# A change to a kernel

A Trainium2 kernel in raw Bass. Each change is traced through the code before it is run; then its result is given, and at the end why.

## The inputs

From the reference program:

~~~python
D_MODEL = 1024
BATCH = 1
SEQ = 256
DEPTH = 2
M_HEADS = 4
M_HEAD_DIM = 128
M_WIDTH = M_HEADS * M_HEAD_DIM
M_CONV = 4
M_CHUNK = 128
M_INIT = -1e30
ROPE_DIM = 64
ROPE_THETA = 10000.0
S_HEADS = 8
S_HEAD_DIM = ROPE_DIM
S_WIDTH = S_HEADS * S_HEAD_DIM
S_KV_RANK = 256
IDX_HEADS = 4
IDX_DIM = ROPE_DIM
IDX_TOPK_MAX = 256
S_QBLOCK = 64
DA_HEADS = 4
DA_HEAD_DIM = ROPE_DIM
DA_V_DIM = 2 * DA_HEAD_DIM
DA_WIDTH = DA_HEADS * DA_V_DIM
DA_QBLOCK = 128
N_BRANCH = 3
BRANCH_WIDTH = 512
FF_DIM = ((8 * D_MODEL + 3 * 256 - 1) // (3 * 256)) * 256
EPS = 1e-6
_SEG_SIZES = (
    2 * M_WIDTH,
    M_WIDTH,
    M_WIDTH,
    2 * M_HEADS,
    S_WIDTH,
    S_KV_RANK,
    IDX_HEADS * IDX_DIM,
    IDX_DIM,
    IDX_HEADS,
    2 * DA_HEADS * DA_HEAD_DIM,
    2 * DA_HEADS * DA_HEAD_DIM,
    DA_WIDTH,
    N_BRANCH * D_MODEL,
)
IN_COLS = sum(_SEG_SIZES)
RET_HEADS = 4
RET_QK_DIM = D_MODEL // RET_HEADS
RET_V_DIM = 2 * RET_QK_DIM
RET_V_TOTAL = RET_HEADS * RET_V_DIM
def setup_inputs(seed=0):
    out = dict(first_inputs(seed))
    for name, value in second_inputs(seed + 1).items():
        if name != "x":
            out[name + "_2"] = value
    return out
def setup_inputs(seed=0):
    import zlib
    import numpy as np
    out = dict(_drawn_inputs(seed))
    spreads = {}
    factors = {'b_gate': 2.691,
     'dsa_kv_norm_g': 3.349,
     'dsa_q_norm_g': 3.19,
     'dsa_k_norm_g': 8.0,
     'norm_ffn0_2': 3.4,
     'norm_final_2': 22.844,
     'norm_mix0_2': 4.488,
     'norm_mix1_2': 8.0,
     'norm_ffn1_2': 64.0}
    for name, (base, spread) in spreads.items():
        noise = np.random.default_rng([zlib.crc32(name.encode()), seed]).standard_normal(out[name].shape)
        drawn = base * np.exp(spread * noise) if base else spread * noise
        out[name] = __import__('jax').numpy.asarray(drawn.astype(out[name].dtype))
    for name, factor in factors.items():
        out[name] = (out[name] * factor).astype(out[name].dtype)
    return out
~~~

## The kernel

This version passes the check below. Parts that the changes do not touch are left out, as marked.

~~~python
import math
from contextlib import ExitStack
import numpy as np
import concourse.bass as bass
from concourse import mybir
F32 = mybir.dt.float32
F32R = mybir.dt.float32r
I32 = mybir.dt.int32
ALU = mybir.AluOpType
ACT = mybir.ActivationFunctionType
AX = mybir.AxisListType
P = 128
D = 1024
KT = D // P
SEQ = 256
TT = SEQ // P
# ... lines 17 to 31 left out
RH = 4
D_FF = 3584
NE = 8
# ... lines 35 to 44 left out
EXPERT_SPLIT = NE * 6 * GROUPS
# ... lines 46 to 51 left out
K_ONE = K_UT + P
K_IOTA = K_ONE + P
K_TRI = K_IOTA + 256
K_COLS = K_TRI + NE * NE
K_COSR, K_SINR, K_DECAY = 0, 256, 512
K2_COLS = K_DECAY + RH * 384
# ... lines 58 to 63 left out
        self.name, self.sem = name, sem
        self.marked, self.seen = 0, {}
    def tick(self, n=1):
        self.marked += n
        return n
class Engine:
    def __init__(self, eng, name, points):
        self.eng, self.name = eng, name
        self.points, self.at_point = points, {}
    def next(self, sig, n=1):
        sig.seen[self.name] = sig.seen.get(self.name, 0) + n
        return sig.seen[self.name]
    def latest(self, sig):
        return sig.marked
# ... lines 78 to 84 stand in the diff
            return ctx.enter_context(nc.sbuf_tensor(name, shape, dt))
        def signal(name):
            return Signal(name, ctx.enter_context(nc.semaphore(name)))
        const = sb("const", [P, K_COLS])
        gcol = sb("gcol", [P, G_ROWS])
        qk_gain = sb("qk_gain", [P, 4, DEPTH, HD])
        gateb = sb("gateb", [M_HEADS, DEPTH * 2])
        bias_parts = sb("bias_parts", [P, HALF], F32R)
        bias_row = sb("bias_row", [P, DEPTH * 6], F32R)
        w_rt = sb("w_rt", [P, KT, NE])
        x = sb("x_resid", [P, TT, D])
        with ExitStack() as room:
            ring_low = room.enter_context(nc.sbuf_tensor("ring_low", [P, RING, UNIT], F32R))
        ring = sb("ring", [P, RING, UNIT])
        iqT = sb("iqT", [P, 2, SEQ])
        ikT = sb("ikT", [P, SEQ])
        ckvT = sb("ckvT", [P, 2, SEQ])
        with ExitStack() as room:
            ybuf_tmp_high = room.enter_context(nc.sbuf_tensor("ybuf_tmp_high", [P, 3 * 4 * SEQ + 4 * HALF], F32R))
        ybuf = sb("ybuf", [P, 3 * 4 * SEQ])
        yT = ybuf[:, :].rearrange("p (b f t) -> p b f t", b=3, f=4)
        table2 = ybuf[:, 0:K2_COLS]
        fin_g = ybuf[:, K2_COLS:K2_COLS + D]
        tmp = sb("tmp", [P, 4, HALF])
        msel = sb("msel", [P, 384])
        rowf = ybuf[0:M_HEADS, :].rearrange("p (r t) -> p r t", t=SEQ)
        ROW_KEY, ROW_MAX, ROW_FLOOR, ROW_I, ROW_F, ROW_SUM, ROW_LOG, ROW_ONE = 0, 1, 2, 4, 5, 6, 7, 8
        xsum = sb("xsum", [P, 4, TT])
        xhalf = sb("xhalf", [P, 2, TT])
        hsum = sb("hsum", [P, 4, 80])
        kA, kB, kY = 0, 50, 66
        nmax = sb("nmax", [P, 16])
        psum_row = sb("psum_row", [P, 3, 16])
        floor = sb("floor", [P, 5, 8])
        lam = sb("lam", [P, 4, 2 * DEPTH])
        dgain = sb("dgain", [P, DEPTH])
        iw = sb("iw", [P, TT, IDX_HEADS])
        idx = sb("idx", [P, 384])
        work = sb("work", [P, 384])
        cz = sb("causal2", [P, SEQ])
        top8 = sb("top8", [P, 8])
        rt = sb("rt", [P, 12, TT, NE])
        cmp = sb("cmp", [P, 2, NE * NE])
# ... lines 128 to 133 stand in the diff
            xnT_low = oT_high[:, KT:2 * KT, :]
        xs = sb("xs", [P, TT, D])
        xnT = sb("xnT", [P, KT, SEQ])
        kv = xs
        with ExitStack() as mixers:
            def mx(name, shape):
                return mixers.enter_context(nc.sbuf_tensor(name, shape, F32))
# ... lines 141 to 153 left out
        with ExitStack() as ffns:
            def fx(name, shape, dt=F32R):
                return ffns.enter_context(nc.sbuf_tensor(name, shape, dt))
# ... lines 157 to 164 left out
        def overlay(name, skip, shape, dt=F32):
            with ExitStack() as room:
                if skip:
                    room.enter_context(nc.sbuf_tensor(name + "_skip", [P, skip // 4], F32))
                return room.enter_context(nc.sbuf_tensor(name, shape, dt))
# ... lines 170 to 173 left out
        rw = overlay("ret_weights", 16 * K, [P, RH, 384])
        rg = overlay("ret_gate", 56 * K, [P, RH, TT, HALF])
# ... lines 176 to 192 left out
        bank = [ctx.enter_context(nc.psum_tensor(f"bank{i}", [P, HALF], F32)) for i in range(8)]
# ... lines 194 to 196 left out
        ident = const[:, K_ID:K_ID + P]
        ones = const[:, K_ONE:K_ONE + P]
        rq = xs[:, :, :].rearrange("p s (k t) -> p (s k) t", t=SEQ)
        rk = xnT
        pick = table2[:, 0:512].rearrange("p (t s) -> p t s", t=TT)
        pickg = table2[:, 512:1024].rearrange("p (t s) -> p t s", t=TT)
# ... lines 203 to 208 stand in the diff
        x_loaded = signal("x_loaded")
        tables_loaded = signal("tables_loaded")
        rows_loaded = signal("gain_rows_loaded")
        params = signal("params_loaded")
        bias_high = signal("gate_bias_high")
        bias_made = signal("gate_bias_parts")
        stored = signal("stored")
        used = signal("weights_used")
        for_act = signal("bank_for_act")
        for_dve = signal("bank_for_dve")
        act_freed = signal("act_emptied")
        dve_freed = signal("dve_emptied")
# ... lines 221 to 236 left out
        xs_act = signal("xs_by_act")
# ... lines 238 to 253 left out
        lam_act = signal("lambda_exps")
        ret_dve = signal("retention_rotated")
        rets_dve = signal("retention_scaled")
        y_high = signal("conv2_out_high")
        y_low = signal("conv2_out_low")
        mask_dve = signal("routing_mask")
# ... lines 260 to 265 stand in the diff
        act_banks, dve_banks, points, unit_read, split_read = [], [], {}, [], []
        unit_of_half, half_read, half_free = [], [], []
        unit_of_column, column_read, column_free = [], [], []
        def unit_k(w, col, n, kh):
            return w[kh * HALF:(kh + 1) * HALF, col:col + n].rearrange("(k p) c -> p k c", p=P)
        def unit_r(w, r):
# ... lines 272 to 312 left out
        block = ctx.enter_context(nc.Block())
        @block.tensor
        def _(eng):
            pe = Engine(eng, "pe", points)
# ... lines 317 to 321 left out
            last = {}
# ... lines 323 to 331 left out
            def take_split(shape):
                issued[0] += 1
                n_split[0] += 1
                unit_of_split.append(issued[0] - 1)
                unit_read.append((low_made, n_split[0]))
# ... lines 337 to 341 left out
            def take_half(j, by_column):
# ... lines 343 to 346 left out
                unit_of_half.append((issued[0] - 1, j, by_column))
                if len(half_free) <= h:
                    half_free.append(half_read[h - HALVES])
                if j == 1:
                    unit_read.append((half_low, h + 1))
                eng.wait_ge(half_low.sem, h + 1)
                return place_half(h, by_column)
            def take_column(shape):
# ... lines 355 to 358 left out
                column_free.append([column_read[j] for j in before] + place_free.pop(i, []))
                k, width = shape
                unit_of_column.append((n, k * width))
# ... lines 362 to 364 left out
            def half_done(ins=None, sig=None):
                if ins is not None:
                    ins.then_inc(used.sem, used.tick())
                half_read.append((sig or used, (sig or used).marked))
            def free_bank(b):
                for sig, token in last.pop(b, []):
                    eng.wait_ge(sig.sem, token)
            def fill(pool):
                i = turn.get(pool, 0)
                turn[pool] = i + 1
                b = pool[i % len(pool)]
                free_bank(b)
                return b
            def hand(ins, b, who):
                sig, banks = (for_act, act_banks) if who == "act" else (for_dve, dve_banks)
                ins.then_inc(sig.sem, sig.tick())
                banks.append(b)
                last[b] = [(act_freed if who == "act" else dve_freed, sig.marked)]
            ALL = tuple(range(8))
            LOW = (0, 1, 2, 3)
# ... lines 385 to 387 left out
            def point(name):
                points.setdefault(name, []).append(
                    {act_freed.name: for_act.marked, dve_freed.name: for_dve.marked})
# ... lines 391 to 416 left out
            def norm_transposes(late=False, idle=(0, 0)):
                filler(idle[0], LOW)
                if not late:
                    eng.wait_ge(xs_act.sem, pe.next(xs_act))
                    eng.wait_ge(xs_dve.sem, pe.next(xs_dve))
                src = x if late else xs
                for kp in range(4):
                    if late and kp % 2 == 0:
                        eng.wait_ge(dve_freed.sem, half_added[kp // 2])
# ... lines 426 to 428 left out
            def give_low(b):
                last[b].append((x_low, x_low.marked + x_low.tick()))
                low_banks.append(b)
# ... lines 432 to 436 left out
            def input_split():
                filler(5, LOW)
                eng.wait_ge(xs_act.sem, pe.next(xs_act))
# ... lines 440 to 443 left out
            def turn_residual(h):
                eng.wait_ge(dve_freed.sem, half_added[h])
# ... lines 446 to 477 left out
            def to_x_split(lhs, ntile, ready, name="out"):
                bs = [fill(ALL) for _ in range(4)]
# ... lines 480 to 507 left out
            def xnT_wait():
                point("xnT")
                eng.wait_ge(act_freed.sem, pe.point("xnT", act_freed))
                eng.wait_ge(dve_freed.sem, pe.point("xnT", dve_freed))
# ... lines 512 to 577 left out
            def tiles(body, big):
                if big is None:
                    body(1)
                else:
                    with eng.If(big):
                        body(1)
                return body(0)
# ... lines 585 to 610 left out
            def turn_hidden(n, big=None):
                eng.wait_ge(dve_freed.sem, pe.point("up", dve_freed))
# ... lines 613 to 670 left out
            def layer(li):
# ... lines 672 to 699 left out
                eng.wait_ge(dve_freed.sem, pe.point("ckvT", dve_freed))
# ... lines 701 to 783 left out
                for j in range(6):
                    tt, _, hs = score_bank(j)
# ... lines 786 to 801 left out
                eng.wait_ge(dve_freed.sem, pe.point("dsa", dve_freed))
# ... lines 803 to 853 left out
            def mlstm_weights():
# ... lines 855 to 864 left out
                for h in range(4):
# ... lines 866 to 869 left out
                    b = fill(ALL)
# ... lines 871 to 873 left out
                    hand(ins, b, "dve")
                    point("weights")
            def mlstm_values():
                eng.wait_ge(act_freed.sem, pe.point("v", act_freed))
                for h in range(4):
                    eng.wait_ge(dve_freed.sem, pe.point("weights", dve_freed))
                    b = fill(ALL)
# ... lines 881 to 883 left out
                    hand(ins, b, "dve")
# ... lines 885 to 888 left out
            for _ in range(8):
# ... lines 890 to 892 left out
            for h in range(RH):
                b = fill(ALL)
# ... lines 895 to 898 left out
                hand(ins, b, "dve")
                point("ret_w")
            for _ in range(3):
# ... lines 902 to 906 left out
            for h in range(RH):
                eng.wait_ge(dve_freed.sem, pe.point("ret_w", dve_freed))
                b = fill(ALL)
                ins = mm(bank[b][:, :], rw[:, h, 0:P], rv[:, 0, h * HALF:(h + 1) * HALF], True, True)
                hand(ins, b, "act")
                b = fill(ALL)
                mm(bank[b][:, :], rw[:, h, P:SEQ], rv[:, 0, h * HALF:(h + 1) * HALF], True, False)
                ins = mm(bank[b][:, :], rw[:, h, SEQ:384], rv[:, 1, h * HALF:(h + 1) * HALF], False, True)
                hand(ins, b, "act")
            point("ret_o")
            def turn_o(h):
                eng.wait_ge(rets_dve.sem, pe.next(rets_dve))
                for fp in (2 * h, 2 * h + 1):
                    transposes(lambda i: rv[:, i % 2, (2 * fp + i // 2) * P:(2 * fp + i // 2 + 1) * P], 4, "act")
                    point("input")
                    give_low(last_bank[0])
            for h in range(1, RH):
# ... lines 924 to 926 left out
            o_at = x_low.marked - 2 * (RH - 1) + 1
            def o_ready(k):
                if k == 4:
                    turn_o(RH - 1)
                    point("o turned")
# ... lines 932 to 937 left out
            for part, who in (("C", "act"), ("h", "dve"), ("B", "dve")):
                for _ in range(4):
# ... lines 940 to 948 left out
            b = fill(ALL)
            for tt in range(TT):
                for k in range(KT):
                    ins = mm(bank[b][:, tt * NE:(tt + 1) * NE], xn_tile(k, tt), w_rt[:, k, :], k == 0, k == KT - 1)
            hand(ins, b, "dve")
            eng.wait_ge(mask_dve.sem, pe.next(mask_dve))
            b = fill(ALL)
            m = [rt[:, R_MASK, tt, :] for tt in range(TT)]
            ut = const[:, K_UT:K_UT + P]
# ... lines 958 to 962 left out
            hand(ins, b, "dve")
            point("slots")
            eng.wait_ge(dve_freed.sem, pe.point("slots", dve_freed))
            def tokens(e):
                return eng.value_load(cnt[0:1, e:e + 1], min_val=0, max_val=SEQ)
            def gather(big):
                eng.wait_ge(pick_dve.sem, pe.next(pick_dve))
                for pair in ((0, 1), (2, 3)):
                    bs = [fill(LOW) for _ in pair]
                    def half(s):
                        last_of = []
                        for b, kp in zip(bs, pair):
                            for j in range(2):
                                for tt in range(TT):
                                    k = 2 * kp + j
                                    ins = mm(bank[b][:, j * SEQ + s * P:j * SEQ + (s + 1) * P],
                                             xs[:, tt, k * P:(k + 1) * P], pick[:, tt, s * P:(s + 1) * P],
                                             tt == 0, tt == 1)
                            last_of.append(ins)
                        return last_of
                    for b, ins in zip(bs, tiles(half, big)):
# ... lines 984 to 990 stand in the diff
                        ins = nc.tensor.transpose(bank[b][:, s * SEQ + tt * P:s * SEQ + (tt + 1) * P],
                                                  pickg[:, tt, s * P:(s + 1) * P], ident)
                hand(ins, b, "act")
# ... lines 994 to 1000 stand in the diff
                    b, tt, h = out
                    return mm(bank[b][:, :], putT[:, s, tt * P:(tt + 1) * P], ysb[:, s, h * HALF:(h + 1) * HALF], **kw)
                with eng.If(big):
                    for out in outs:
                        product(1, out, first=True, final=False)
                        product(0, out, first=False, final=True).then_inc(for_dve.sem, 1)
                with eng.Else():
                    for out in outs:
                        hand(product(0, out, first=True, final=True), out[0], "dve")
                        if ends:
                            point("x")
# ... lines 1012 to 1024 stand in the diff
                    if i == GROUPS - 1:
                        before_last(HALF, HALF, big)
                    else:
                        if i:
# ... lines 1029 to 1042 stand in the diff
        @block.scalar
        def _(eng):
            act = Engine(eng, "act", points)
            nth = [0]
            points_x = [False]
            def A(out, in_, func, **kw):
                return nc.scalar.activation(out, in_, func, **kw)
            def take():
                eng.wait_ge(for_act.sem, act.next(for_act))
# ... lines 1052 to 1060 left out
            def evac_features(gain, dst, pairs):
                for kp in pairs:
                    b = take()
                    for j in range(2):
                        k = 2 * kp + j
# ... lines 1066 to 1068 left out
            BY_TILE = ((0, 0), (0, 1), (1, 0), (1, 1))
            BY_HALF = ((0, 0), (1, 0), (0, 1), (1, 1))
            def square(order):
                for tt, h in order:
                    if points_x[0]:
                        eng.wait_ge(dve_freed.sem, act.point("x", dve_freed))
                    c = slice(h * HALF, (h + 1) * HALF)
                    unread = tmp[:, 2 * h + tt, :] if order is BY_HALF else xs[:, tt, c]
# ... lines 1077 to 1082 left out
            def highs(gain, dst=parts, pairs=range(4)):
                for kp in pairs:
                    b = take()
                    for j in range(2):
                        k = 2 * kp + j
# ... lines 1088 to 1091 left out
            def half_highs(count):
                for _ in range(count):
# ... lines 1094 to 1102 left out
            def column_highs(count):
                for _ in range(count):
# ... lines 1105 to 1115 left out
            def norm(gain, evacuate=None, order=BY_TILE):
                norm_root(order)
                eng.wait_ge(rstd_dve.sem, act.next(rstd_dve))
                A(xs[:, 1, :], x[:, 1, :], ACT.Copy, scale=xsum[:, 3, 1:2]).then_inc(xs_act.sem, xs_act.tick())
# ... lines 1120 to 1124 left out
            def expert_high(units, first=dense_splits):
                for _ in range(units):
# ... lines 1127 to 1143 left out
            def ffn_act(groups, gain, first):
                ups = [group_units(i, groups)[0] for i in range(len(groups))]
                downs = [n // 256 for _, n in groups]
# ... lines 1147 to 1166 left out
            def experts_act():
                for e in range(NE):
                    for i in range(GROUPS):
                        expert_high(2)
                        gated(HALF)
                        if i + 1 < GROUPS:
# ... lines 1173 to 1180 stand in the diff
                        expert_high(3)
                    bs = [take() for _ in range(4)]
                    for i, b in enumerate(bs):
                        h = i % 2
                        A(ysb[:, 1 - i // 2, h * HALF:(h + 1) * HALF], b[:, :],
                          ACT.Copy).then_inc(act_freed.sem, act_freed.tick())
            def layer(li):
                norm(G_MIX + 8 * li, order=BY_TILE[2:] + BY_TILE[:2] if li else BY_TILE)
                eng.wait_ge(act_freed.sem, act.point("xnT", act_freed))
                eng.wait_ge(dve_freed.sem, act.point("xnT", dve_freed))
# ... lines 1191 to 1208 left out
                def turned_heads(first):
                    for w in (first, first + 1):
                        for half in range(2):
                            copy(hT4[:, w, 2 * half:2 * half + 2, :].rearrange("p f t -> p (f t)"))
                def exps(highs_at=None):
                    for j in range(6):
# ... lines 1215 to 1218 left out
                        for i, h in enumerate(hs):
# ... lines 1220 to 1242 left out
                eng.wait_ge(act_step.sem, act.latest(act_step))
# ... lines 1244 to 1264 left out
                eng.wait_ge(dve_freed.sem, act.point("floor", dve_freed))
                A(floor[:, 1, :], floor[:, 0, :], ACT.Exp).then_inc(floor_act.sem, floor_act.tick())
                for h in range(M_HEADS):
                    eng.wait_ge(dve_freed.sem, act.point("exponents", dve_freed))
                    for s, c in enumerate((slice(0, SEQ), slice(SEQ, 384))):
# ... lines 1270 to 1291 left out
                for half in range(2):
                    b = take()
                    ins = A(yT[:, 2, 2 * half:2 * half + 2, :].rearrange("p f t -> p (f t)"), b[:, :], ACT.Copy,
# ... lines 1295 to 1337 left out
            for h in range(RH):
                bs = [take(), take()]
# ... lines 1340 to 1343 left out
                eng.wait_ge(act_freed.sem, act.latest(act_freed))
# ... lines 1345 to 1364 left out
            for c in range(4):
                half_highs(2)
                eng.wait_ge(dve_freed.sem, act.point("conv2 B", dve_freed))
# ... lines 1368 to 1377 left out
            ins.then_inc(xs_act.sem, xs_act.tick())
            expert_high(1)
            eng.wait_ge(diff2_dve.sem, act.next(diff2_dve))
            A(rt2[:, 3, :], rt2[:, 2, :], ACT.Exp).then_inc(exp2_act.sem, exp2_act.tick())
# ... lines 1382 to 1386 left out
        def _(eng):
# ... lines 1388 to 1394 left out
            def then(ins):
                ins.then_inc(dve_step.sem, dve_step.tick())
                eng.wait_ge(dve_step.sem, dve.latest(dve_step))
            def emptied(ins):
                ins.then_inc(dve_freed.sem, dve_freed.tick())
                eng.wait_ge(dve_freed.sem, dve.latest(dve_freed))
            def bc(ap, n):
                return ap.unsqueeze(len(ap.shape)).broadcast_to([*ap.shape, n])
            def mean_squares(o, i, n):
                V.tensor_scalar(o, i, 1.0 / n, EPS, ALU.mult, ALU.add).then_inc(mean_sq.sem, mean_sq.tick())
# ... lines 1405 to 1407 left out
            def norm_inverse():
                eng.wait_ge(squares.sem, dve.next(squares))
                then(V.tensor_tensor(xsum[:, 0, :], xhalf[:, 0, :], xhalf[:, 1, :], ALU.add))
                mean_squares(xsum[:, 1, :], xsum[:, 0, :], D)
                ins = inverse_root(xsum, slice(0, TT))
                ins.then_inc(rstd_dve.sem, rstd_dve.tick())
                eng.wait_ge(rstd_dve.sem, dve.latest(rstd_dve))
            def evac_features(gain):
                for kp in (1, 3):
                    b = take()
                    for j in range(2):
                        k = 2 * kp + j
# ... lines 1420 to 1424 left out
                    ins.then_inc(dve_freed.sem, dve_freed.tick())
            BY_TILE = ((0, 0), (0, 1), (1, 0), (1, 1))
            BY_HALF = ((0, 0), (1, 0), (0, 1), (1, 1))
            def norm(gain, evacuate=None):
                norm_inverse()
                V.tensor_scalar(xs[:, 0, :], x[:, 0, :], xsum[:, 3, 0:1], None,
                                ALU.mult).then_inc(xs_dve.sem, xs_dve.tick())
                (evacuate or evac_features)(gain)
            def lows(gain, dst=parts, pairs=range(4)):
                for kp in pairs:
                    eng.wait_ge(act_freed.sem, dve.point("input", act_freed))
                    b = bank[low_banks[nth_low[0]]]
                    nth_low[0] += 1
                    for j in range(2):
                        k = 2 * kp + j
# ... lines 1440 to 1443 left out
            def weights_low(units):
                for _ in range(units):
# ... lines 1446 to 1452 left out
            def half_lows(count):
                for _ in range(count):
# ... lines 1455 to 1465 left out
            def turned_low(kp):
                eng.wait_ge(act_freed.sem, dve.point("input", act_freed))
                b = bank[low_banks[nth_low[0]]]
                nth_low[0] += 1
                high, low = (merged_parts[i][:, 2 * kp:2 * kp + 2, :].rearrange("p f t -> p (f t)") for i in range(2))
                V.tensor_tensor(low, b[:, :], high.bitcast(F32), ALU.subtract).then_inc(x_low.sem, 1)
            def add_to_x(order=BY_TILE):
                for tt, h in order:
                    b = take()
                    o = x[:, tt, h * HALF:(h + 1) * HALF]
                    ins = V.tensor_tensor(o, b[:, :], o, ALU.add)
                    ins.then_inc(dve_freed.sem, dve_freed.tick())
                eng.wait_ge(dve_freed.sem, dve.latest(dve_freed))
            def to_ffn(gain, units=0):
                for h in range(2):
                    add_to_x(BY_HALF[2 * h:2 * h + 2])
                    weights_low(units if h else 0)
                    lows(gain, pairs=(2 * h, 2 * h + 1))
            def hidden_product(n, normed=True):
                eng.wait_ge(act_freed.sem, dve.point("gate", act_freed))
                for tt in (1, 0):
# ... lines 1487 to 1492 left out
                    ins.then_inc(dve_freed.sem, dve_freed.tick())
            def hidden_lows(n, late):
                eng.wait_ge(act_freed.sem, dve.point("turned", act_freed))
# ... lines 1496 to 1501 left out
            def ffn_dve(groups, ready=1):
                for i in range(len(groups) + 1):
                    up, dn = group_units(i, groups)
                    if i == 0:
                        weights_low(2 * up + 1 - ready)
                    else:
                        weights_low((up or dn) - (1 if i < 2 else 0))
                        hidden_lows(groups[i - 1][1], i == len(groups))
                        if up:
# ... lines 1511 to 1530 stand in the diff
                        lows(G_FFN1)
                        weights_low(3)
                add_to_x()
            def heads_sum(src, n_heads, width, o):
                sq = tmp[:, 0, 0:n_heads * width].rearrange("p (h d) -> p h d", h=n_heads)
                then(V.tensor_tensor(sq, src, src, ALU.mult))
                then(V.tensor_reduce(o, sq, AX.X, ALU.add))
            def heads(ap, h):
                return ap.rearrange("p (h d) -> p h d", h=h)
            def rope(src, nh, tt, inverse, gain, dst=None, done=None):
# ... lines 1541 to 1543 left out
                if inverse is not None:
                    then(V.tensor_tensor(a, v, bc(inverse, HD), ALU.mult))
                    then(V.tensor_tensor(a, a, gain.unsqueeze(1).broadcast_to([P, nh, HD]), ALU.mult))
                    v = a
                c2 = const[:, K_C2 + tt * HD:K_C2 + (tt + 1) * HD].unsqueeze(1).broadcast_to([P, nh, HD])
                s2 = const[:, K_S2 + tt * HD:K_S2 + (tt + 1) * HD].unsqueeze(1).broadcast_to([P, nh, HD])
# ... lines 1550 to 1553 left out
                ins = V.tensor_tensor(heads(src, nh) if dst is None else dst, a, t, ALU.add)
                sig = done or dve_step
                ins.then_inc(sig.sem, sig.tick())
                eng.wait_ge(sig.sem, dve.latest(sig))
            def setup():
                eng.wait_ge(params.sem, 16 * PARAMS)
                V.tensor_tensor(bias_row[:, :], ident[:, 0:DEPTH * 6], ident[:, 32:32 + DEPTH * 6], ALU.add)
                then(V.tensor_scalar(bias_parts[:, :], const[:, 0:HALF], 0.0, None, ALU.mult))
# ... lines 1562 to 1566 left out
                eng.wait_ge(setup_dve.sem, dve.latest(setup_dve))
# ... lines 1568 to 1570 left out
                V.tensor_reduce(lam[:, 0, :], prod, AX.X, ALU.add).then_inc(lam_dve.sem, lam_dve.tick())
                eng.wait_ge(lam_dve.sem, dve.latest(lam_dve))
# ... lines 1573 to 1583 left out
                then(V.tensor_copy(cz[:, P:SEQ], const[:, K_DIAG:K_DIAG + P]))
            def mlstm_rows(li):
                b = take()
                for g, r in enumerate((ROW_I, ROW_F)):
                    ins = V.tensor_scalar(rowf[:, r, :], b[0:4, g * SEQ:(g + 1) * SEQ],
                                          gateb[:, 2 * li + g:2 * li + g + 1], None, ALU.add)
# ... lines 1590 to 1593 left out
            def mlstm_scans():
# ... lines 1595 to 1598 left out
                then(V.tensor_tensor_scan(total, one, f, 0.0, ALU.mult, ALU.add))
# ... lines 1600 to 1603 left out
                eng.wait_ge(row_dve.sem, dve.latest(row_dve))
            nth_column = [0]
            def column_lows(count):
                for _ in range(count):
# ... lines 1608 to 1619 left out
            def convolve(li):
                for f in range(KT):
# ... lines 1622 to 1629 left out
                    then(V.tensor_scalar(o, cpad[:, f, 0:SEQ], w[0], gcol[:, G_CB + li * KT + f:G_CB + li * KT + f + 1],
                                         ALU.mult, ALU.add))
                    for j in range(1, 4):
                        ins = V.scalar_tensor_tensor(o, cpad[:, f, j:j + SEQ], w[j], o, ALU.mult, ALU.add)
# ... lines 1634 to 1645 left out
            def mlstm_weights():
                b = take()
                V.tensor_copy(floor[:, 0:5:4, :],
                              b[:, 0:16].rearrange("p (a c) -> p a c", a=2)).then_inc(dve_freed.sem, dve_freed.tick())
                for h in range(M_HEADS):
# ... lines 1651 to 1653 left out
                    ins.then_inc(dve_freed.sem, dve_freed.tick())
# ... lines 1655 to 1658 left out
                    ins.then_inc(dve_freed.sem, dve_freed.tick())
# ... lines 1660 to 1709 left out
            def scores(mask):
                for j in range(6):
# ... lines 1712 to 1720 left out
                    eng.wait_ge(score_dve.sem, dve.latest(score_dve))
            def layer(li):
# ... lines 1723 to 1759 left out
                ins.then_inc(dve_freed.sem, dve_freed.tick())
# ... lines 1761 to 1795 left out
                for tt in range(TT):
# ... lines 1797 to 1799 left out
                    ins.then_inc(dve_freed.sem, dve_freed.tick())
# ... lines 1801 to 1847 left out
                for tt in range(TT):
                    b = take()
                    V.tensor_copy(yb[:, tt, :], b[:, :]).then_inc(dve_freed.sem, dve_freed.tick())
                eng.wait_ge(dve_freed.sem, dve.latest(dve_freed))
# ... lines 1852 to 1876 left out
            for i in range(8):
# ... lines 1878 to 1886 left out
                o = (rq, rk)[i // RH]
                f = 2 * (i % RH)
                V.tensor_tensor(o[:, f, :], u[0], u[1], ALU.subtract)
                V.tensor_tensor(o[:, f + 1, :], u[2], u[3], ALU.add).then_inc(ret_dve.sem, ret_dve.tick())
                eng.wait_ge(ret_dve.sem, dve.latest(ret_dve))
                half_lows(1)
            half_lows(4)
            for h in range(RH):
                b = take()
                d = table2[:, K_DECAY + h * 384:K_DECAY + (h + 1) * 384]
                ins = V.tensor_tensor(rw[:, h, :], b[:, 0:384], d, ALU.mult)
                ins.then_inc(dve_freed.sem, dve_freed.tick())
# ... lines 1899 to 1909 left out
            def o_lows(h):
                for fp in (2 * h, 2 * h + 1):
                    eng.wait_ge(act_freed.sem, dve.point("input", act_freed))
# ... lines 1913 to 1918 left out
            for h in range(1, RH):
# ... lines 1920 to 1922 left out
            gate_o(RH - 1)
            half_lows(4)
            o_lows(RH - 1)
# ... lines 1926 to 1930 left out
            add_to_x(BY_TILE[2:] + BY_TILE[:2])
            norm(G_MIX1, input_lows)
            half_lows(8)
            for c in range(4):
# ... lines 1935 to 1937 left out
                pair = slice(2 * c, 2 * c + 2)
                emptied(V.tensor_tensor(cu[:, pair, :], b[:, :].rearrange("p (f t) -> p f t", f=2), cC[:, pair, :],
                                        ALU.mult))
                for f in (2 * c, 2 * c + 1):
                    w = [gcol[:, G_CW2 + j * KT + f:G_CW2 + j * KT + f + 1] for j in range(3)]
                    then(V.tensor_scalar(cC[:, f, :], cu[:, f, :], w[2], None, ALU.mult))
                    for j in (1, 0):
                        o = cC[:, f, 2 - j:SEQ]
                        then(V.scalar_tensor_tensor(o, cu[:, f, 0:SEQ - 2 + j], w[j], o, ALU.mult, ALU.add))
                half_lows(1)
            for c in range(4):
                pair = slice(2 * c, 2 * c + 2)
                b = take()
                V.tensor_tensor(cC[:, pair, :], b[:, :].rearrange("p (f t) -> p f t", f=2), cC[:, pair, :],
                                ALU.mult).then_inc(dve_freed.sem, dve_freed.tick())
                eng.wait_ge(dve_freed.sem, dve.latest(dve_freed))
                half_lows(2)
                eng.wait_ge(y_high.sem, c + 1)
                V.tensor_tensor(yparts[:, 1, pair, :], cC[:, pair, :], yparts[:, 0, pair, :].bitcast(F32),
# ... lines 1957 to 1959 left out
            add_to_x(BY_HALF)
# ... lines 1961 to 1963 left out
            r = [rt[:, i, :, :] for i in range(12)]
            emptied(V.tensor_copy(r[R_LOGIT], b[:, 0:16].rearrange("p (t e) -> p t e", t=TT)))
            tri = const[:, K_TRI:K_TRI + NE * NE].rearrange("p (a b) -> p a b", a=NE)
            for tt in range(TT):
                l = rt[:, R_LOGIT, tt, :]
                other = l.unsqueeze(1).broadcast_to([P, NE, NE])
                mine = bc(l, NE)
                c0, c1 = (cmp[:, i, :].rearrange("p (a b) -> p a b", a=NE) for i in range(2))
                V.tensor_tensor(c0, other, mine, ALU.is_gt)
                then(V.tensor_tensor(c1, other, mine, ALU.is_equal))
                then(V.tensor_tensor(c1, c1, tri, ALU.mult))
                then(V.tensor_tensor(c0, c0, c1, ALU.add))
                then(V.tensor_reduce(rt[:, R_RANK, tt, :], c0, AX.X, ALU.add))
            V.tensor_scalar(r[R_M0], r[R_RANK], 0.0, None, ALU.is_equal)
            V.tensor_scalar(r[R_M1], r[R_RANK], 1.0, None, ALU.is_equal)
            V.tensor_scalar(r[R_MASK], r[R_RANK], 2.0, None, ALU.is_lt).then_inc(mask_dve.sem, mask_dve.tick())
            eng.wait_ge(mask_dve.sem, dve.latest(mask_dve))
            for i, m in enumerate((R_M0, R_M1)):
                then(V.tensor_tensor(r[R_TMP], r[m], r[R_LOGIT], ALU.mult))
                then(V.tensor_reduce(rt2[:, i, :], r[R_TMP], AX.X, ALU.add))
            then(V.tensor_tensor(rt2[:, 2, :], rt2[:, 1, :], rt2[:, 0, :], ALU.subtract))
            V.tensor_tensor(rt2[:, 2, :], rt2[:, 2, :], xsum[:, 3, :], ALU.mult).then_inc(diff2_dve.sem, diff2_dve.tick())
            eng.wait_ge(exp2_act.sem, dve.next(exp2_act))
            then(V.tensor_scalar(rt2[:, 4, :], rt2[:, 3, :], 1.0, None, ALU.add))
            then(V.reciprocal(rt2[:, 4, :], rt2[:, 4, :]))
            then(V.tensor_tensor(rt2[:, 5, :], rt2[:, 3, :], rt2[:, 4, :], ALU.mult))
            then(V.tensor_tensor(r[R_GATE], r[R_M0], bc(rt2[:, 4, :], NE), ALU.mult))
            then(V.tensor_tensor(r[R_TMP], r[R_M1], bc(rt2[:, 5, :], NE), ALU.mult))
            then(V.tensor_tensor(r[R_GATE], r[R_GATE], r[R_TMP], ALU.add))
            then(V.tensor_scalar(r[R_TMP], r[R_MASK], -1000.0, 1000.0, ALU.mult, ALU.add))
            b = take()
            V.memset(route[:, :, :, NE:NE + 1], 0.0)
            V.memset(cnt[:, NE:NE + 1], 0)
            V.tensor_copy(cnt[:, 0:NE], b[:, 16:24])
            V.tensor_copy(route[:, 1, :, 0:NE], r[R_GATE])
# ... lines 1999 to 2011 stand in the diff
            norm_inverse()
# ... lines 2013 to 2018 stand in the diff
            n = 0
            def load(dst, src, sig):
                eng.dma_start(dst, src).then_inc(sig.sem, sig.tick(16))
            def parameters():
                load(qk_gain[:, :, :, :], a["head_gains"].partition_broadcast(P), params)
                load(lamv[:, :, :, :], a["diff_lambda"].partition_broadcast(P), params)
# ... lines 2025 to 2031 left out
            load(const[:, :], a["tables"], tables_loaded)
# ... lines 2033 to 2092 left out
            eng.dma_start(table2, a["tables2"]).then_inc(late.sem, late.tick(16))
# ... lines 2094 to 2099 left out
            for col in (D, 2 * D, 0):
                pairs_of(a["conv_w_in_2"], col, 4)
            rows_of(a["conv_w_out_2"], 4)
            for e in range(NE):
                for i in range(GROUPS + 1):
                    if i < GROUPS:
                        for name in ("moe_w_gate_2", "moe_w_up_2"):
                            for kh in range(2):
                                stream(a[name][e, i, kh], (1, UNIT))
# ... lines 2109 to 2114 stand in the diff
def tables():
    t = np.zeros((P, K_COLS), np.float32)
    t2 = np.zeros((P, K2_COLS), np.float32)
    f = np.float32
    pos = np.arange(SEQ, dtype=f)
    inv = (1.0 / np.power(f(10000.0), np.arange(0, HD, 2, dtype=f) / f(HD))).astype(f)
    ang = (pos[:, None] * inv[None, :]).astype(f)
    c, s = np.cos(ang), np.sin(ang)
    for tt in range(TT):
# ... lines 2124 to 2129 left out
    row, col = np.arange(P)[:, None], np.arange(P)[None, :]
    for h in range(RH):
# ... lines 2132 to 2137 left out
    t[:, K_DIAG:K_DIAG + P] = np.where(col <= row, 0.0, NEG)
    t[:, K_CMT:K_CMT + P] = np.where(row <= col, 0.0, NEG)
    t[:, K_CMT + SEQ:K_CMT + 384] = t[:, K_CMT:K_CMT + P]
    t[:, K_UT:K_UT + P] = row < col
    t[:, K_ONE:K_ONE + P] = 1.0
    t[:, K_IOTA:K_IOTA + SEQ] = np.arange(SEQ)
    e = np.arange(NE)
# ... lines 2145 to 2152 left out
def kernel(**inputs):
# ... lines 2154 to 2161 left out
    arrays["tables"], arrays["tables2"] = tables()
    for name in ("moe_w_gate_2", "moe_w_up_2"):
        w = arrays[name].reshape(NE, 2, 4, P, GROUPS, HALF).transpose(0, 4, 1, 3, 2, 5)
        arrays[name] = np.ascontiguousarray(w).reshape(NE, GROUPS, 2, P, UNIT)
    w = arrays["moe_w_down_2"].reshape(NE, 2 * GROUPS, 2, P, D).transpose(0, 1, 3, 2, 4)
    arrays["moe_w_down_2"] = np.ascontiguousarray(w).reshape(NE, 2 * GROUPS, P, UNIT)
# ... lines 2168 to 2173 stand in the diff
~~~

## The check

Each version is built for the chip and then run in the instruction-level simulator with its race detector on. The run must end, and the outputs must be finite and agree with the reference within bounds. A version can fail by a data race, a semaphore race, a deadlock, NaN or inf, wrong values, a read of memory that it has not written, or a refusal by the build. The simulator fills memory that was never written with NaN and refuses most reads of bytes that still belong to an earlier tile.

## Change 1, to the kernel above

~~~diff
--- before.py
+++ after.py
@@ -78,7 +78,7 @@
     def point(self, name, sig):
         i = self.at_point[name, sig.name] = self.at_point.get((name, sig.name), -1) + 1
         return self.points[name][i][sig.name]
-def build(nc, a, out):
+def build(nc, a, out, token_rows, expert_rows):
     ctx = ExitStack()
     with ctx:
         def sb(name, shape, dt=F32):
@@ -128,6 +128,7 @@
         rt2 = sb("rt2", [P, 6, TT])
         cnt = sb("cnt", [P, NE + 1], I32)
         route = sb("route", [P, 2, TT, NE + 1])
+        row_at = sb("row_at", [P, 4 * TT], I32)
         with ExitStack() as room:
             oT_high = room.enter_context(nc.sbuf_tensor("oT_high", [P, 2 * KT, SEQ], F32R))
             xs_low = oT_high[:, 0:KT, :]
@@ -203,6 +204,9 @@
         putT = ckvT
         ysb = xnT[:, :, :].rearrange("p (s k) t -> p s (k t)", s=2)
         R_LOGIT, R_RANK, R_M0, R_M1, R_TMP, R_MASK, R_GATE, R_SLOT = range(8)
+        zeros = table2[:, 0:D]
+        def gathered(c, tt):
+            return table2[:, tt * D:(tt + 1) * D] if c else xs[:, tt, :]
         hb = tmp[:, 0:2, :]
         sg = tmp[:, 2:4, :]
         loaded = [signal(f"weights_loaded{i}") for i in range(RING)]
@@ -260,6 +264,13 @@
         diff2_dve = signal("routing_difference")
         exp2_act = signal("routing_exp")
         pick_dve = signal("pick_ready")
+        rows_dve = signal("row_numbers")
+        tokens_put = signal("token_rows_written")
+        tokens_loaded = signal("expert_tokens_loaded")
+        y_stored = signal("expert_rows_stored")
+        zeros_made = signal("zeros_made")
+        zero_stored = signal("zero_rows_stored")
+        y_gathered = signal("expert_rows_gathered")
         late = signal("second_tables_loaded")
         out_dve = signal("output_ready")
         low_banks, unit_of_split = [], []
@@ -984,7 +995,25 @@
                         hand(ins, b, "act")
                         point("input")
                         give_low(b)
+            def turn_tokens(e, big):
+                eng.wait_ge(tokens_loaded.sem, 16 * e)
+                for pair in ((0, 1), (2, 3)):
+                    bs = [fill(LOW) for _ in pair]
+                    def half(s):
+                        last_of = []
+                        for b, kp in zip(bs, pair):
+                            for j in range(2):
+                                k = 2 * kp + j
+                                ins = nc.tensor.transpose(bank[b][:, j * SEQ + s * P:j * SEQ + (s + 1) * P],
+                                                          xs[:, s, k * P:(k + 1) * P], ident)
+                            last_of.append(ins)
+                        return last_of
+                    for b, ins in zip(bs, tiles(half, big)):
+                        hand(ins, b, "act")
+                        point("input")
+                        give_low(b)
             def turn_put():
+                eng.wait_ge(pick_dve.sem, pe.next(pick_dve))
                 b = fill((4, 5, 6, 7))
                 for s in range(2):
                     for tt in range(TT):
@@ -994,7 +1023,7 @@
                 point("put")
             def combine(big, ends=False):
                 filler(3 if ends else 0, LOW)
-                eng.wait_ge(act_freed.sem, pe.point("y", act_freed))
+                eng.wait_ge(act_freed.sem, pe.point("last y", act_freed))
                 eng.wait_ge(act_freed.sem, pe.point("put", act_freed))
                 outs = [(fill((4, 5, 6, 7)), tt, h) for tt in range(TT) for h in range(2)]
                 def product(s, out, **kw):
@@ -1012,13 +1041,12 @@
             eng.wait_ge(xs_act.sem, pe.next(xs_act))
             big = tokens(0) > P
             gather(big)
+            point("tokens turned")
             eng.wait_ge(x_low.sem, x_low.marked)
             for e in range(NE):
                 for i in range(GROUPS):
                     gate_or_up(HALF, "act", big)
                     gate_or_up(HALF, "dve", big)
-                    if i == 0 and e:
-                        combine(big_before)
                     if i == 1:
                         for b in (4, 5, 6, 7):
                             free_bank(b)
@@ -1029,14 +1057,15 @@
                             down_split(HALF, i == 1, False, big)
                         turn_hidden(HALF, big)
                         hidden_at[0] = hidden_low.marked
-                    if i == 0:
+                    if i == 0 and e + 1 == NE:
                         turn_put()
                 big_before = big
                 if e + 1 < NE:
                     big = tokens(e + 1) > P
-                    gather(big)
+                    turn_tokens(e + 1, big)
+                    point("tokens turned" if e + 2 < NE else "last tokens turned")
                 down_split(HALF, False, True, big_before)
-                point("y")
+                point("y" if e + 1 < NE else "last y")
                 if e + 1 < NE:
                     eng.wait_ge(x_low.sem, x_low.marked)
             combine(big_before, True)
@@ -1173,8 +1202,9 @@
                             expert_high(4 if i else 2)
                         else:
                             expert_high(3 if e + 1 < NE else 2)
+                            eng.wait_ge(y_stored.sem, 16 * e)
                         hidden_high(HALF, i == GROUPS - 1)
-                        if i == 0:
+                        if i == 0 and e + 1 == NE:
                             copy(putT.rearrange("p s t -> p (s t)"))
                     if e + 1 < NE:
                         highs(G_FFN1)
@@ -1511,20 +1541,28 @@
                             weights_low(up + dn)
                     if i < len(groups):
                         hidden_product(groups[i][1], normed=False)
+            def last_picks(iota):
+                for tt in range(TT):
+                    s, g = (route[:, i, tt, NE - 1:NE] for i in range(2))
+                    ins = V.tensor_scalar(pickg[:, tt, :], iota, s, g, ALU.is_equal, ALU.mult)
+                ins.then_inc(pick_dve.sem, pick_dve.tick())
+            def add_gathered(c, tt):
+                eng.wait_ge(y_gathered.sem, 16 * 2 * TT)
+                o = x[:, tt, :]
+                then(V.scalar_tensor_tensor(o, gathered(c, tt), rt2[:, 4 + c, tt:tt + 1], o, ALU.mult, ALU.add))
             def experts_dve():
                 for e in range(NE):
                     for i in range(GROUPS):
                         weights_low(3 if i else 2)
                         hidden_product(HALF)
-                        if i == 0 and e:
-                            add_to_x()
+                        if e + 1 == NE and 2 <= i < 6:
+                            add_gathered((i - 2) // 2, i % 2)
                         weights_low(1)
                         if i and (i + 1 < GROUPS or e + 1 < NE):
                             weights_low(1)
                         hidden_lows(HALF, i == GROUPS - 1)
-                        if i == 0 and e + 1 < NE:
-                            eng.wait_ge(for_act.sem, dve.point("put", act_freed))
-                            picks(e + 1)
+                        if (e, i) == (0, 0):
+                            last_picks(const[:, K_IOTA:K_IOTA + SEQ])
                         if i + 1 < GROUPS:
                             weights_low(1)
                     if e + 1 < NE:
@@ -1999,13 +2037,24 @@
             emptied(V.tensor_tensor(route[:, 0, :, 0:NE], b[:, 0:16].rearrange("p (t e) -> p t e", t=TT), r[R_TMP],
                                     ALU.add))
             iota = const[:, K_IOTA:K_IOTA + SEQ]
-            def picks(e):
+            def first_picks():
                 for tt in range(TT):
-                    s, g = (route[:, i, tt, e:e + 1] for i in range(2))
-                    V.tensor_scalar(pick[:, tt, :], iota, s, None, ALU.is_equal)
-                    ins = V.tensor_scalar(pickg[:, tt, :], iota, s, g, ALU.is_equal, ALU.mult)
+                    ins = V.tensor_scalar(pick[:, tt, :], iota, route[:, 0, tt, 0:1], None, ALU.is_equal)
                 ins.then_inc(pick_dve.sem, pick_dve.tick())
-            picks(0)
+            def row_numbers():
+                first_of = rt[:, 8, 0, :]
+                then(V.tensor_scalar(first_of, iota[:, 0:NE], float(SEQ), None, ALU.mult))
+                then(V.tensor_tensor(r[9], route[:, 0, :, 0:NE], first_of.unsqueeze(1).broadcast_to([P, TT, NE]),
+                                     ALU.add))
+                row = rt[:, 11, 0, 0:4]
+                for i, m in enumerate((R_M0, R_M1)):
+                    then(V.tensor_tensor(r[10], r[m], r[9], ALU.mult))
+                    then(V.tensor_reduce(row[:, 2 * i:2 * i + 2], r[10], AX.X, ALU.add))
+                V.tensor_copy(row_at[:, 0:4], row)
+                V.tensor_scalar(row_at[:, 4:8], row, float((NE - 1) * SEQ), None, ALU.min).then_inc(rows_dve.sem, rows_dve.tick())
+            eng.wait_ge(zero_stored.sem, 16 * (2 * NE + 1))
+            first_picks()
+            row_numbers()
             lows(G_FFN1)
             weights_low(3)
             experts_dve()
@@ -2013,6 +2062,31 @@
             for tt in range(TT):
                 ins = V.scalar_tensor_tensor(xs[:, tt, :], x[:, tt, :], xsum[:, 3, tt:tt + 1], fin_g[:, :], ALU.mult, ALU.mult)
             ins.then_inc(out_dve.sem, out_dve.tick())
+        @block.gpsimd
+        def _(eng):
+            pool = Engine(eng, "pool", points)
+            def row_of(i):
+                return bass.IndirectOffsetOnAxis(ap=row_at[:, i:i + 1], axis=0)
+            for _ in range(RH):
+                eng.wait_ge(dve_freed.sem, pool.point("ret_w", dve_freed))
+            nc.gpsimd.memset(zeros, 0.0).then_inc(zeros_made.sem, zeros_made.tick())
+            eng.wait_ge(zeros_made.sem, pool.next(zeros_made))
+            for i in range(2 * NE):
+                eng.dma_start(token_rows[i * P:(i + 1) * P, :], zeros).then_inc(zero_stored.sem, zero_stored.tick(16))
+                eng.wait_ge(zero_stored.sem, pool.next(zero_stored, 16))
+            eng.dma_start(expert_rows[(NE - 1) * SEQ:(NE - 1) * SEQ + 1, :], zeros[0:1, :]).then_inc(zero_stored.sem, zero_stored.tick(16))
+            eng.wait_ge(zero_stored.sem, pool.next(zero_stored, 16))
+            eng.wait_ge(rows_dve.sem, pool.next(rows_dve))
+            eng.wait_ge(xs_act.sem, pool.latest(xs_act))
+            for i in range(2 * TT):
+                eng.indirect_dma_start(out=token_rows[:, :], out_offset=row_of(i), in_=xs[:, i % TT, :],
+                                       in_offset=None).then_inc(tokens_put.sem, tokens_put.tick(16))
+            eng.wait_ge(y_stored.sem, 16 * (NE - 1))
+            eng.wait_ge(act_freed.sem, pool.point("last tokens turned", act_freed))
+            eng.wait_ge(act_freed.sem, pool.point("put", act_freed))
+            for i in range(2 * TT):
+                eng.indirect_dma_start(out=gathered(i // TT, i % TT), out_offset=None, in_=expert_rows[:, :],
+                                       in_offset=row_of(2 * TT + i)).then_inc(y_gathered.sem, y_gathered.tick(16))
         @block.sync
         def _(eng):
             sp = Engine(eng, "sp", points)
@@ -2109,6 +2183,15 @@
                     if i:
                         for r in range(2):
                             stream(a["moe_w_down_2"][e, 2 * (i - 1) + r], (1, UNIT))
+                    if i == 2 and e:
+                        eng.wait_ge(act_freed.sem, sp.point("y", act_freed))
+                        rows = expert_rows[(e - 1) * SEQ:e * SEQ, :].rearrange("(s p) c -> p s c", p=P)
+                        eng.dma_start(rows, ysb).then_inc(y_stored.sem, y_stored.tick(16))
+                    if i == 2 and e + 1 < NE:
+                        eng.wait_ge(tokens_put.sem, 16 * 2 * TT)
+                        eng.wait_ge(act_freed.sem, sp.point("tokens turned", act_freed))
+                        rows = token_rows[(e + 1) * SEQ:(e + 2) * SEQ, :].rearrange("(s p) c -> p s c", p=P)
+                        eng.dma_start(xs[:, :, :], rows).then_inc(tokens_loaded.sem, tokens_loaded.tick(16))
             eng.wait_ge(out_dve.sem, sp.next(out_dve))
             eng.dma_start(out.rearrange("b (t p) c -> p (b t) c", p=P), xs[:, :, :]).then_inc(stored.sem, stored.tick(16))
             eng.wait_ge(stored.sem, sp.next(stored, 16))
@@ -2168,6 +2251,8 @@
     aps = {name: nc.dram_tensor("in_" + name, v.shape, mybir.dt.from_np(v.dtype), kind="ExternalInput").ap()
            for name, v in arrays.items()}
     out = nc.dram_tensor("out", (1, SEQ, D), F32, kind="ExternalOutput").ap()
-    build(nc, aps, out)
+    token_rows = nc.dram_tensor("token_rows", (NE * SEQ, D), F32, kind="Internal").ap()
+    expert_rows = nc.dram_tensor("expert_rows", ((NE - 1) * SEQ + 1, D), F32, kind="Internal").ap()
+    build(nc, aps, out, token_rows, expert_rows)
     r = run_bass_kernel_spmd(nc, [{"in_" + k: v for k, v in arrays.items()}], core_ids=[0])
     return r.results[0]["out"]
~~~

### Trace

1. Hunks in order.
- `build` gains `token_rows`, `expert_rows`.
- `row_at` [P, 8] I32 is added: 32 bytes per partition.
- `zeros` = `table2[:, 0:1024]`; `gathered(c, tt)` is `xs[:, tt, :]` or `table2[:, tt*1024:...]`.
- Seven new semaphores.
- PE: `turn_tokens` is new, `turn_put` waits `pick_dve`, `combine` waits "last y", the per-expert `combine` is gone, and points "tokens turned" / "last tokens turned" / "y" / "last y" are set.
- ACT: waits `y_stored` 16*e at the last group; putT is copied for the last expert only.
- DVE: `last_picks`, `add_gathered`, `first_picks`, `row_numbers`; a `zero_stored` wait.
- GpSimd: a new block with memset, zero stores, scatters, gathers.
- SP: y stores and token loads.
- `kernel`: two Internal DRAM tensors, 2048 and 1793 rows.

2. Does `zeros` overwrite live table data? `K_DECAY` = 512 and `K2_COLS` = 512 + 1536 = 2048, so columns 0:1024 hold cos, sin, decay 0 and part of decay 1. Pool calls `pool.point("ret_w", dve_freed)` four times. PE records that point after each of four hands, and DVE increments `dve_freed` after each multiply by `d`. The fourth value follows all decay reads. The printed rotation results on DVE precede them, each ended by a `ret_dve` wait. The lines holding the rotation's table reads are left out. `fin_g` begins at 2048 and is untouched.

3. Zero stores: 16 stores of 128 rows cover rows 0..2047 of `token_rows`. The seventeenth writes row 7*256 = 1792 of `expert_rows`. Each is waited by `pool.next(zero_stored, 16)`, so the semaphore runs 16, 32, ..., 272. DVE waits `16 * (2 * NE + 1)` = 272 before `first_picks` writes `pick` (0:512). Later `last_picks` writes `pickg` (512:1024). The WAR is closed by that wait. The memset itself is ordered before the stores by `zeros_made`.

4. Row numbers. `first_of` = iota 0..7 times 256. `r[9]` = slot + 256e. Multiplying by the `R_M0` or `R_M1` mask and summing over experts gives one row per token and choice, written to `row[:, 2i:2i+2]`. So column 2i+tt serves choice i, tile tt. `row_of(i)` with `xs[:, i % TT, :]` agrees: i = 0, 1 are choice 0, and 2, 3 are choice 1. Columns 4..7 take min(row, 1792), so expert 7 tokens name the zero row. The largest scatter index is 1792 + 255 = 2047, in range. `rt` has 12 planes and 8 to 11 lie above `R_SLOT` = 7. Each dependent operation ends in `then`. The two `row_at` writes read a finished `row`, and the second carries `rows_dve`. The first has no increment, but the DVE queue is strict FIFO and the passing kernel's loops also signal only on their last instruction. The Trainium skill's DVE page warns about a dependent read without a wait; nothing on DVE reads `row_at` here.

5. Scatters: Pool waits `rows_dve` and the total of `xs_act`. The last printed `xs_act` mark is the one before `diff2_dve`, the same phase that PE waits for before `gather`. Four indirect DMAs are in flight together. Do they touch the same bytes? One (token, choice) pair owns one (expert, slot) row, slots being exclusive prefix counts, so addresses are disjoint. The Trainium skill's DMA page requires unique indices within one scatter, which holds. SP waits for `16 * 2 * TT` = 64, the total of all four, so a shared semaphore cannot be met early. A detector that compares whole access patterns, not addresses, could still object; the page's code cannot settle that.

6. Token loads. "tokens turned" is recorded after `gather` and after `turn_tokens(1)` to `(6)` (e + 2 < 8 for e = 0..5): seven entries. SP consumes one for each e = 0..6: seven. At e = 0 it waits for `gather` to be emptied by ACT, then loads rows 256..511 into `xs`; PE waits `tokens_loaded` ≥ 16. At e = 3 entry 3 is `turn_tokens(3)`, rows for expert 4 load, and PE waits 64. At e = 6 it loads expert 7, PE waits 112. Since the recorded value follows the hand of each transpose bank, PE has finished reading `xs`. The rows `(s p) c` match `xs[:, s, ...]` and the transpose into columns s*128. Unfilled slots are zeros, so nothing unwritten is read.

7. Stores of y. "y" is recorded for e = 0..6 and taken by SP at e = 1..7, i == 2. The store reads `ysb`, which ACT rewrites only after `y_stored` ≥ 16*e: at e = 1 it needs 16, the store of expert 0; at e = 7 it needs 112. Rows 0..1791 plus the zero row fill all 1793 rows. Columns of s = 1 for a small expert are stale, but no row index names them, and ACT copied those banks before the change too.

8. Deadlock at e = 7? DVE reaches `add_gathered` at i = 2 after `weights_low` counts of 1+3 for this expert before its trip, then 2+1+1 at i = 0, 3+1+1+1 at i = 1, and 3 at i = 2. That sums to 17. SP streams 4 + 6 + 6 = 16 units before the seventh y store. DVE therefore has already lowered every unit ahead of that store, so SP is past its ring waits. "y" of expert 6 and "last tokens turned" were emptied earlier, and "put" comes from `turn_put` and the ACT copy at i = 0, neither of which needs DVE's i = 2 step. `turn_put`'s second `pick_dve` count was raised by DVE in the first trip, (0, 0). No cycle.

9. At earlier experts SP waits at i == 2 of e for events of expert e-1 and for `turn_tokens(e)`. Those use units streamed before that point, including all of e-1's downs under i = `GROUPS`. `tokens_put` needs Pool past its earlier waits, `rows_dve`, issued before `experts_dve`, and the total of `xs_act`, which PE waits for before `gather`. No cycle there either.

10. Gathers overwrite `xs` (choice 0) and `table2[:, 0:2048]` (choice 1). `xs` was last read by `turn_tokens(7)`, closed by "last tokens turned". `pick` was read by the first `gather`, earlier on PE; `pickg` by `turn_put`, closed by "put". DVE waits 64 on `y_gathered`, the full total. `add_gathered` pairs i = 2, 3, 4, 5 to (0,0), (0,1), (1,0), (1,1), with gate planes `rt2[:, 4 + c, ...]`, that is planes 4 and 5 of six. Expert 7's share is zero there and comes through `putT` and `combine`, so it is counted once.

11. Removed work: PE's per-expert combine and DVE's `add_to_x` at i == 0 disappear together, so DVE bank takes stay paired. Banks 4..7 go from the ACT copy to the next down accumulation, guarded by `free_bank` on `act_freed`. In `combine`, "put" and "last y" each have one entry and one PE use.

12. Final use of `xs`: ACT's square scratch waits on "x" points, which follow DVE's additions in queue order; DVE's output write follows its `y_gathered` wait. Operands are legal: GpSimd touches only SBUF, and DMA endpoints are SBUF and DRAM.

13. Weighing: no fault found. The riskiest new access is the gather over `xs` and `table2`, closed by the waits on "last tokens turned" and "put". The residual doubt is how the four unsequenced indirect DMAs are judged, and the 32 added bytes, whose total cannot be formed. The forecast is a pass.

Verdict before the run: it passes the check (chance of passing: 73 in 100).

### Result

The version passed the check. It also gave the right result on a Trainium2 chip.

## Why change 1 passed

A near version produced NaN or inf:

~~~text
NonfiniteError: token_rows has 196608 nan elements, 75%
~~~

From that version to this one (the hunks that bear on the fault; 3 others are left out):

~~~diff
--- before.py
+++ after.py
@@ -205,5 +205,5 @@
         ysb = xnT[:, :, :].rearrange("p (s k) t -> p s (k t)", s=2)
         R_LOGIT, R_RANK, R_M0, R_M1, R_TMP, R_MASK, R_GATE, R_SLOT = range(8)
-        zero_row = table2[0:1, 1024:1024 + D]
+        zeros = table2[:, 0:D]
         def gathered(c, tt):
             return table2[:, tt * D:(tt + 1) * D] if c else xs[:, tt, :]
@@ -2043,16 +2044,14 @@
             def row_numbers():
                 first_of = rt[:, 8, 0, :]
-                V.memset(zero_row, 0.0)
                 then(V.tensor_scalar(first_of, iota[:, 0:NE], float(SEQ), None, ALU.mult))
                 then(V.tensor_tensor(r[9], route[:, 0, :, 0:NE], first_of.unsqueeze(1).broadcast_to([P, TT, NE]),
                                      ALU.add))
-                row, last_row, at = rt[:, 11, 0, 0:4], rt[:, 11, 0, 4:8], rt[:, 11, 1, 0:4]
+                row = rt[:, 11, 0, 0:4]
                 for i, m in enumerate((R_M0, R_M1)):
                     then(V.tensor_tensor(r[10], r[m], r[9], ALU.mult))
                     then(V.tensor_reduce(row[:, 2 * i:2 * i + 2], r[10], AX.X, ALU.add))
-                then(V.tensor_scalar(last_row, row, float((NE - 1) * SEQ), float(NE * SEQ), ALU.is_ge, ALU.mult))
-                then(V.tensor_tensor(at, row, last_row, ALU.max))
                 V.tensor_copy(row_at[:, 0:4], row)
-                V.tensor_copy(row_at[:, 4:8], at).then_inc(rows_dve.sem, rows_dve.tick())
+                V.tensor_scalar(row_at[:, 4:8], row, float((NE - 1) * SEQ), None, ALU.min).then_inc(rows_dve.sem, rows_dve.tick())
+            eng.wait_ge(zero_stored.sem, 16 * (2 * NE + 1))
             first_picks()
             row_numbers()
@@ -2069,4 +2068,13 @@
             def row_of(i):
                 return bass.IndirectOffsetOnAxis(ap=row_at[:, i:i + 1], axis=0)
+            for _ in range(RH):
+                eng.wait_ge(dve_freed.sem, pool.point("ret_w", dve_freed))
+            nc.gpsimd.memset(zeros, 0.0).then_inc(zeros_made.sem, zeros_made.tick())
+            eng.wait_ge(zeros_made.sem, pool.next(zeros_made))
+            for i in range(2 * NE):
+                eng.dma_start(token_rows[i * P:(i + 1) * P, :], zeros).then_inc(zero_stored.sem, zero_stored.tick(16))
+                eng.wait_ge(zero_stored.sem, pool.next(zero_stored, 16))
+            eng.dma_start(expert_rows[(NE - 1) * SEQ:(NE - 1) * SEQ + 1, :], zeros[0:1, :]).then_inc(zero_stored.sem, zero_stored.tick(16))
+            eng.wait_ge(zero_stored.sem, pool.next(zero_stored, 16))
             eng.wait_ge(rows_dve.sem, pool.next(rows_dve))
             eng.wait_ge(xs_act.sem, pool.latest(xs_act))
~~~

The easiest break was SP's load of a whole expert, `token_rows[(e + 1) * SEQ:(e + 2) * SEQ, :]`, although the scatters fill only the slots that tokens were routed to. `eng.dma_start(token_rows[i * P:(i + 1) * P, :], zeros)`, run for 16 values of i, writes all 2048 rows first. The order comes from the code: Pool waits for each store, DVE waits for 272 before `row_numbers`, and the scatters wait for `rows_dve`; SP then waits for `tokens_put` at 64.

The near version has the scatters and no zero stores to `token_rows`. Its message counts 196608 NaN elements at 75%, so the access covered 262144 elements: 256 rows of 1024, one expert's load. 192 rows were unwritten and 64 written. The message names only the tensor; in the code shown, SP's load of 256 rows is the only read of `token_rows`, and its size is that of the access.

The deciding rule is the simulator's, as the check states it: memory never written holds NaN. In the near version `zero_row` is a single row, and the printed hunks show no store of it to `token_rows`. What the chip would read from such rows is not run.

Reusing `table2[:, 0:D]` for the zeros is held by the four waits on "ret_w", and the later `pick` writes by the wait for 272.

The trace in hindsight. Step 6 decided it: "Unfilled slots are zeros, so nothing unwritten is read", with step 3 supplying the 17 stores and the count of 272. The near version's NaN is exactly the case that step closes.

The pass settles step 5's doubt for the checker: the four scatters in flight together were accepted. The space doubt of step 13 is settled by the build.

Step 2 rested on left-out rotation reads, and step 5 on the last printed `xs_act` mark with later lines left out. Step 4 closed the first `row_at` copy, which carries no increment, on queue order and the older loops' habit; the page gives no completion order from that alone. The chip run gave the right result but does not prove that order.

To carry over. When a scatter fills a DRAM buffer by routed row numbers and a later DMA reads whole blocks of it, check that every row of the block is written first, including slots that no token takes, and that the fill is waited for before the scatter.
